# A change to a kernel

A Trainium2 kernel in raw Bass. Each change is traced through the code before it is run; then its result is given, and at the end why.

## The inputs

From the reference program:

~~~python
D_MODEL = 2048
BATCH = 1
SEQ = 512
DEPTH = 1
DEC_BATCH = 8
DEC_SEQ = 8
PAST_LEN = 2048
PAGE_SIZE = 128
ATT_WIDTH = D_MODEL // 2
SSM_WIDTH = D_MODEL - ATT_WIDTH
HEAD_DIM = 128
N_ATT_HEADS = ATT_WIDTH // HEAD_DIM
SSM_GROUP = 16
N_SSM_GROUPS = SSM_WIDTH // SSM_GROUP
SSM_STATE = 64
D_FF = 4 * D_MODEL
Q_BLOCK = 128
ALPHA = (2 * DEPTH) ** 0.25
BETA = (8 * DEPTH) ** -0.25
LN_EPS = 1e-5
N_MOD = 6
IN_COLS = 3 * ATT_WIDTH + N_ATT_HEADS + SSM_WIDTH
SCALE = HEAD_DIM ** -0.5
FORGET_BIAS_LO = 2.0
FORGET_BIAS_HI = 10.0
kernel_name = "fox_s5_parallel_heads_deepnorm_adaln_step"
~~~

The reference program's inputs, by name, type and shape:

~~~text
x_prompt: float32 [1, 512, 2048]
x_sample: float32 [8, 8, 2048]
c_prompt: float32 [1, 2048]
c_sample: float32 [8, 2048]
cache_k: float32 [1, 160, 128, 8, 128]
cache_v: float32 [1, 160, 128, 8, 128]
cache_logf: float32 [1, 160, 128, 8]
state_ssm_re: float32 [1, 8, 64, 64]
state_ssm_im: float32 [1, 8, 64, 64]
page_table: int32 [8, 16]
w_ada: float32 [1, 2048, 12288]
b_ada: float32 [1, 12288]
w_in: float32 [1, 2048, 4104]
b_f: float32 [1, 8]
w_o: float32 [1, 2048, 2048]
a_re: float32 [1, 64, 64]
a_im: float32 [1, 64, 64]
log_dt: float32 [1, 64]
b_re: float32 [1, 64, 64, 16]
b_im: float32 [1, 64, 64, 16]
c_re: float32 [1, 64, 16, 64]
c_im: float32 [1, 64, 16, 64]
d_skip: float32 [1, 64, 16]
w_glu: float32 [1, 64, 16, 32]
b_glu: float32 [1, 64, 32]
ln1_g: float32 [1, 2048]
ln1_b: float32 [1, 2048]
w_up: float32 [1, 2048, 8192]
w_down: float32 [1, 8192, 2048]
ln2_g: float32 [1, 2048]
ln2_b: float32 [1, 2048]
~~~

## The kernel

This version passes the check below. Parts that the changes do not touch are left out, as marked.

~~~python
import math
from contextlib import ExitStack
import concourse.bass as bass
from concourse import mybir
ALU = mybir.AluOpType
ACT = mybir.ActivationFunctionType
AX = mybir.AxisListType
F32 = mybir.dt.float32
F32R = mybir.dt.float32r
I32 = mybir.dt.int32
P = 128
D = 2048
KC = D // P
SEQ = 512
NB = 8
NQ = 8
NS = NB * NQ
NT = SEQ // P
# ... lines 19 to 26 left out
GC = 16
NST = 64
T = 8
NCH = SEQ // T
NJ = NCH + NB
GP = G // 2
# ... lines 33 to 48 left out
CW = 512
LAG = 3
class Own:
    def __init__(self, eng, sem):
        self.eng, self.sem, self.n = eng, sem, 0
    def __call__(self, ins):
        ins.then_inc(self.sem, 1)
        self.n += 1
        self.eng.wait_ge(self.sem, self.n)
# ... lines 58 to 61 left out
def program(nc, a, o):
    with ExitStack() as ctx:
# ... lines 64 to 71 left out
        REUSED = {"page0": ("ada_full0", 176), "page1": ("ada_full1", 176), "page2": ("ada_full2", 176),
# ... lines 73 to 78 left out
                  "d_const": ("hsel", 1), "totl": ("lf_e", 1), "offs": ("f_acc", 1), "D": ("lg", 1),
                  "D_out": ("v_out", 64), "exp": ("p_T", 32), "pt_t": ("p_t", 32), "pt_ev": ("kout", 8),
                  "o_n": ("kturn", 8), "o_T": ("tokT", 3), "o_ev": ("lfT", 1), "z2": ("lfo", 1),
                  "mix_hi": ("X_re", 16), "mix_lo": ("X_im", 16), "mix_lo_v": ("silu", 1), "x1": ("X_t", 16), "r_hi": ("X_T", 16),
                  "r_lo": ("s_acc", 16), "r_sq": ("S_ev", 16), "y_row": ("y_acc", 16), "y_out": ("gelu", 16),
                  "y_acc2": ("glu", 16), "qz0": ("gain", 1), "qz": ("powers", 1), "draw0": ("bb", 1),
# ... lines 85 to 91 stand in the diff
            return REUSED[name][1] if name in REUSED else 0
        def S(name):
            if name in REUSED:
                name = REUSED[name][0]
            if name not in sems:
                sems[name] = ctx.enter_context(nc.semaphore(name))
            return sems[name]
# ... lines 99 to 117 left out
        mv = const("mv", [P, 2])
# ... lines 119 to 124 left out
        soft = const("soft", [P, 8])
        pages = const("pages", [1, NB * PAGES], I32)
        pageid = const("pageid", [P, 1], I32)
        m8 = const("m8", [P, T])
# ... lines 129 to 147 left out
        u_d = scratch("u_d", (AW, T, NJ))
# ... lines 149 to 160 left out
        ust = at("ust", [P, 4, T, NCH], R0 + 53248)
# ... lines 162 to 197 left out
        def split_dve(e, g, gl):
            e.wait_ge(S("w_hi"), g + 1)
            nc.vector.tensor_tensor(wlo[gl % NW][:, :, :], rawt(g)[:, :, :],
                                    whi[gl % NW][:, :, :].bitcast(F32), ALU.subtract).then_inc(S("w_lo"), 1)
        def load_w(e, g, gl, src, first):
            if raw_before(g) is not None:
                e.wait_ge(S("w_lo"), raw_before(g) + 1)
            e.dma_start(rawt(g)[:, :, :], src.rearrange("(k p) n -> p k n", p=P)).then_inc(raw_count(g)[0], 16)
        def pe_chunk(e, c, g0, gl0, kinds, nk, hi, lo, sm, free, after=None, need=None, close=True, end=None,
                     tiles=range(TILES), where=bank):
            for gi in range(nk // GK if end is None else end):
                e.wait_ge(S("w_lo"), g0 + gi + 1)
                hw, lw = whi[(gl0 + gi) % NW], wlo[(gl0 + gi) % NW]
                for k2 in range(GK):
                    k = gi * GK + k2
                    for t in tiles:
# ... lines 214 to 219 left out
                        if t < NT and kinds == "w":
                            n = slice(t * P, t * P + P)
# ... lines 222 to 224 left out
                        elif t < NT:
                            n = slice(t * P, t * P + P)
# ... lines 227 to 238 left out
        def norm_dve(e, own, name, src, t, wait, rnd=0, dst=None, st=None):
# ... lines 240 to 244 left out
            if st is None:
                for i in range(4):
                    ins = nc.vector.bn_stats(stats[0:r, i, :], src[0:r, i * 512:i * 512 + 512])
                own(ins)
                st = stats[0:r, :, :]
            own(nc.vector.bn_aggr(mv[0:r, :], st.rearrange("p a b -> p (a b)")))
            nc.vector.tensor_scalar(rstd[0:r, 0:1], mv[0:r, 1:2], EPS, None, ALU.add).then_inc(S(name + "_var"), 1)
            e.wait_ge(S(name + "_std"), n)
            own(nc.vector.reciprocal(rstd[0:r, 1:2], rstd[0:r, 0:1]))
            dst = src[0:r, :] if dst is None else dst
            return nc.vector.tensor_scalar(dst, src[0:r, :], mv[0:r, 0:1], rstd[0:r, 1:2],
                                           ALU.subtract, ALU.mult)
# ... lines 257 to 262 left out
        def norm2_act(e, t, rnd):
            r = tile_rows(t)
            v = (rstd[0:r, 0:1], soft[0:r, 6:7])[rnd - 1]
# ... lines 266 to 270 left out
        def turn_pe(e, name, src, t, rnd=0, only=None):
            e.wait_ge(S(name + "_xn"), TILES * rnd + t + 1)
            for i, (tt, q) in enumerate(GROUPS):
# ... lines 274 to 278 left out
                if t < NT:
                    for b in range(4):
                        mm = nc.tensor.transpose(acc[:, b * P:b * P + P],
                                                 src[:, (4 * q + b) * P:(4 * q + b + 1) * P], ident[:, :])
                else:
                    for b in range(8):
                        mm = nc.tensor.transpose(acc[:, b * NS:b * NS + NS],
                                                 src[0:NS, (8 * q + b) * P:(8 * q + b + 1) * P], ident[0:NS, 0:NS])
                mm.then_inc(S(name + "_turn"), 1)
        def turn_keep(e, t):
            for i, (tt, q) in enumerate(GROUPS):
# ... lines 290 to 292 left out
                if t < NT:
                    dst, src = xv[:, 4 * q:4 * q + 4, t * P:t * P + P], ps[4 + 2 * (i % 2)][:, :].rearrange(
                        "p (k n) -> p k n", k=4)
                else:
                    dst, src = xsv[:, 8 * q:8 * q + 8, :], ps[4 + 2 * (i % 2)][:, :].rearrange("p (k n) -> p k n", k=8)
                nc.scalar.activation(dst, src, ACT.Copy).then_inc(S("a_val"), 1)
        def modulate(e, own, j):
# ... lines 300 to 306 left out
            ks = slice(4 * j, 4 * j + 4)
            shape = [P, 4, NB, NQ]
            v = xsv[:, ks, :].rearrange("p k (b q) -> p k b q", b=NB)
            sc = modT[:, KC + 4 * j:KC + 4 * j + 4, 1:1 + NB].unsqueeze(3).to_broadcast(shape)
            sh = modT[:, ks, 1:1 + NB].unsqueeze(3).to_broadcast(shape)
            own(nc.vector.tensor_tensor(v, v, sc, ALU.mult))
            nc.vector.tensor_tensor(v, v, sh, ALU.add).then_inc(S("m_val"), 1)
            for k in (4 * j + 1, 4 * j + 3):
                e.wait_ge(S("m_hi"), k + j + 1)
                nc.vector.tensor_tensor(xlo[:, k, :], xv[:, k, :], xhi[:, k, :].bitcast(F32),
                                        ALU.subtract).then_inc(S("m_low"), 1)
            e.wait_ge(S("m_hi"), 5 * j + 5)
            nc.vector.tensor_tensor(xsm[:, ks, NS:2 * NS], xsv[:, ks, :], xsm[:, ks, 0:NS].bitcast(F32),
                                    ALU.subtract).then_inc(S("m_low"), 1)
        def modulate_high(e, j):
# ... lines 322 to 325 left out
            ks = slice(4 * j, 4 * j + 4)
            nc.scalar.activation(xsm[:, ks, 0:NS], xsv[:, ks, :], ACT.Copy).then_inc(S("m_hi"), 1)
        def modulate_low(e, k):
            e.wait_ge(S("m_hi"), k + k // 4 + 1)
            nc.gpsimd.tensor_tensor(xlo[:, k, :], xv[:, k, :], xhi[:, k, :].bitcast(F32),
                                    ALU.subtract).then_inc(S("m_lo"), 1)
        def turn_rows(e, own, name, shift):
            for i, (t, q) in enumerate(GROUPS):
# ... lines 334 to 341 left out
                sh = modT[:, shift * KC + 8 * q:shift * KC + 8 * q + 8, 1:1 + NB]
                own(nc.vector.tensor_tensor(vv, ps[turn_bank(i)][:, :].rearrange("p (k b q) -> p k b q", k=8, b=NB),
                                            sc.unsqueeze(3).to_broadcast(shape), ALU.mult))
                nc.vector.tensor_tensor(vv, vv, sh.unsqueeze(3).to_broadcast(shape),
# ... lines 346 to 368 left out
        def turn_pool(e, name, i):
            e.wait_ge(S(name + "_hi"), i + 1)
            nc.gpsimd.tensor_tensor(turn_dst(i, 1), turn_src(i), turn_dst(i, 0).bitcast(F32),
                                    ALU.subtract).then_inc(S(name + "_lo"), 1)
# ... lines 373 to 403 left out
        def gate_dma(e, ev):
            kind, m = ev
# ... lines 406 to 432 left out
        def ada_event_pe(e, ev):
            kind, m = ev
            i = gate_index(m)
            if kind == "turn":
                e.wait_ge(S("ada_g"), m + 1)
                e.wait_ge(S("ada_m"), m)
                done = sum(1 for k in range(ADA1, m) if gate_index(k) is not None)
                if done:
                    e.wait_ge(S("gate_row"), done)
# ... lines 442 to 449 left out
        def ada_slot(e, x):
# ... lines 451 to 464 left out
            ev = ada_events(x)
# ... lines 466 to 480 left out
        def p_sp(e):
# ... lines 482 to 489 left out
            for i, src in enumerate([qs_d, o["k_sample"][0].rearrange("b q h d -> (b q) (h d)"), us_d]):
                e.dma_start(tok[:, i, :], src).then_inc(S("tok_in"), 16)
# ... lines 492 to 516 left out
        def p_pool(e):
# ... lines 518 to 522 left out
            for k in range(8):
                e.dma_start(u_d[k * P:k * P + P, :, NCH:NJ], usb[:, k, :, :]).then_inc(S("usb_out"), 16)
# ... lines 525 to 528 left out
            for t in range(NT):
                e.wait_ge(S("kout"), 2 * t + 2)
                e.dma_start(o["k_prompt"][0, 0, t * P:t * P + P].rearrange("s h d -> s (h d)"),
                            kout[t][:, :]).then_inc(S(f"k_out{t % 2}"), 16)
# ... lines 533 to 538 left out
            sh = [P, GP, GC]
# ... lines 540 to 549 left out
            e.wait_ge(S("cc"), 2)
            for i in range(2):
                done = ("Y_re", "Y_im")[i]
                for k in range(2):
                    gs = slice(GH * k, GH * k + GH)
                    sh = [P, GH, T, GC]
# ... lines 556 to 561 left out
                    nc.gpsimd.tensor_tensor(y, y, ytmp[:, :, :, :], (ALU.add, ALU.subtract)[i]).then_inc(S(done), 1)
                    e.wait_ge(S(done), k + 1)
        def p_pe(e):
# ... lines 565 to 601 left out
            def values(h):
                e.wait_ge(S("p_T"), 4 * h + 4)
                if h >= 1:
                    e.wait_ge(S("cc"), 2)
# ... lines 606 to 652 left out
        def p_dve(e):
# ... lines 654 to 665 left out
            nc.vector.tensor_tensor(nhl[lo, :], nraw[lo, :], nhl[lo, :].bitcast(F32), ALU.subtract).then_inc(
# ... lines 667 to 710 left out
        def p_act(e):
# ... lines 712 to 742 left out
            for h in range(H):
# ... lines 744 to 754 left out
                if h == 1:
                    for i in range(2):
# ... lines 757 to 759 left out
                        nc.scalar.activation(cc[:, i], cT, ACT.Copy, scale=(1.0, -1.0)[i]).then_inc(S("cc"), 1)
                if h == H - 1:
                    e.wait_ge(S("powers"), 1)
                    nc.scalar.activation(ps[3][:, :], PR[:, :, :, :].rearrange("p i g t -> p (i g t)"), ACT.Copy).then_inc(
                        S("prp"), 1)
# ... lines 765 to 767 left out
        zs_d = scratch("zs_d", (AW, T, NJ))
        GH = GP // 2
        NX = GP // 2
        Y = [at(f"Y{i}", [P, GP, T + 1, GC], W0 + 18432 * i) for i in range(2)]
        Sj = at("Sj", [P, NJ, 2, GP], W0 + 36864)
        ytmp = at("ytmp", [P, GH, T, GC], W0 + 36864)
# ... lines 774 to 778 left out
        Hd = at("Hd", [P, 2, GP, NJ], W0 + 92160)
        craw = at("craw", [P, 2, 4, P], W0 + 36864)
        Kst = at("Kst", [32, GP, T * GC], W0 + 92160)
# ... lines 782 to 784 left out
        Xn = [at(f"Xn{i}", [P, 2, 2, T, GC], W0 + (73728, 94208)[i]) for i in range(2)]
        XT = [at(f"XT{i}", [P, 4, P], W0 + 87552 + 2048 * i) for i in range(2)]
        xtmp = at("xtmp", [P, 2, T, GC], W0 + 121344)
        xtmp2 = at("xtmp2", [P, 2, T, GC], W0 + 119296)
        wbd = at("wbd", [P, 8, 2, P], W0 + 110592)
        zg = at("zg", [P, 8, T * NJ], W0 + 55296)
        Hst = at("Hst", [P, NCH + 1, 2, GP], R0 + 16384)
        bb = at("bb", [P, 2, GP, GC], W0 + 111104)
        bt = at("bt", [P, 2, GP, GC], W0 + 40960)
        cc = at("cc", [P, 2, GP, GC], W0 + 115200)
        Mb = [at(f"Mb{i}", [P, 8, P], R0 + 33280 + 4096 * i) for i in range(3)]
        P9 = at("P9", [P, T + 1, 2, GP], R0 + 49664)
        PR = at("PR", [P, 2, GP, T], R0 + 56064)
        hs = at("hs", [P, 2, NB, GP], R0 + 47616)
        prm = at("prm", [P, 16, GP], R0 + 51968)
        rt = at("rt", [P, 2, 2, GP], R0 + 54016)
# ... lines 801 to 809 left out
        L16 = at("L16", [P, 2, GP], R0 + 60416)
        L32 = at("L32", [P, 2, GP], R0 + 60672)
        h0r = at("h0r", [P, 2, 2, P], R0 + 16384)
        hout = at("hout", [P, 2, 3, P], W0 + 118784)
        zr = at("zr", [P, 8, T, NJ], R0 + 16384)
        XP = 8
        GLN = T * NJ // 2
# ... lines 817 to 822 left out
        GK0 = GW + NX - 2
# ... lines 824 to 878 left out
        def s_sp(e):
# ... lines 880 to 889 left out
            e.dma_start(kpad_d.rearrange("g c w -> (g c) w").rearrange("(p x) w -> p x w", p=P)[:, :, 0:112],
                        zt[:, :, :]).then_inc(S("k_out"), 16)
            for g in range(GW + 8, GR):
                adw_load(e, g)
            e.wait_ge(S("k_out"), 16)
            e.wait_ge(S("s_acc"), NX)
            e.wait_ge(S("X_im"), NX)
# ... lines 897 to 901 left out
            e.dma_start(kpad_d.rearrange("(gp r) c w -> (r c) gp w", r=2)[:, :, 112:240], Kst[:, :, :]).then_inc(
                S("k_out"), 16)
            e.wait_ge(S("ada_used"), NGC * ADA - 4)
            e.wait_ge(S("k_out"), 32)
            def z_store(q):
                e.wait_ge(S("gelu"), 4 * q + 4)
                for t in range(T):
# ... lines 909 to 915 left out
            for b in range(8):
# ... lines 917 to 920 left out
                for s in range(T):
                    w = (T - 1 - s) * GC
# ... lines 923 to 955 left out
        def s_pe(e):
# ... lines 957 to 967 left out
            def inputs(b):
# ... lines 969 to 971 left out
                if b >= 2:
                    e.wait_ge(S("S_ev"), b - 1)
# ... lines 974 to 982 left out
            for b in range(NX):
                if b + 1 < NX:
# ... lines 985 to 999 left out
            for b in range(8):
                if b >= 2:
                    e.wait_ge(S("K_ev"), b - 1)
                for q in range(4):
                    gp = 4 * b + q
                    acc = ps[6 + b % 2]
                    nc.tensor.matmul(acc[0:32, q * P:q * P + P], Kbd[:, 0, gp, :], Y[0][:, gp, 0:T, :], start=True,
# ... lines 1007 to 1009 left out
                    mm = nc.tensor.matmul(acc[0:32, q * P:q * P + P], Kbd[:, 1, gp, :], Y[1][:, gp, 0:T, :],
# ... lines 1011 to 1018 left out
            e.wait_ge(S("scan_end"), B("scan_end") + 1)
            for g in range(GR, GR + 4):
                adw_pe(e, g)
            e.wait_ge(S("ada_g"), ADA - 1)
            e.wait_ge(S("ada_m"), ADA - 1)
            def states():
                e.wait_ge(S("hs"), 1)
                for i in range(2):
                    for k in range(2):
                        nc.tensor.transpose(ps[0][:, (2 * i + k) * P:(2 * i + k + 1) * P],
# ... lines 1029 to 1035 stand in the diff
                if b >= 2:
                    e.wait_ge(S("gelu"), 2 * b - 2)
                for q in range(4):
                    gp = 4 * b + q
                    acc = [ps[2 + 2 * (b % 2) + r][:, q * NJ:q * NJ + NJ] for r in range(2)]
                    for r in range(2):
                        nc.tensor.matmul(acc[r], Mb[b % 3][:, 2 * q + r, :], U[:, 2 * gp + r, :], start=True,
                                         stop=False)
                    for i in range(2):
                        for r in range(2):
                            rp = slice(r * 64, r * 64 + 64)
                            mm = nc.tensor.matmul(acc[r], Y[i][rp, gp, 1:T + 1, :], Hd[rp, i, gp, :], start=False,
# ... lines 1048 to 1074 left out
                if b % 2 == 1 and b >= 3:
                    gates(b // 2 - 1)
            gates(3)
        def s_pool(e):
            own = owns["pool"]
            p_done(e)
            e.dma_start(pageid[:, :], a["page_table"].rearrange("b (k o) -> (b k) o", o=1)).then_inc(S("pageid"), 16)
# ... lines 1082 to 1089 stand in the diff
                                 a["cache_logf"][0].rearrange("n s h -> n (s h)"),
                                 bass.IndirectOffsetOnAxis(ap=pageid[:, 0:1], axis=0)).then_inc(S("lf_in"), 16)
            e.wait_ge(S("ada_used"), NGC * ADA)
            nc.gpsimd.memset(wbd[:, 4:8, :, :], 0.0).then_inc(S("wbd0"), 1)
            nc.gpsimd.memset(one[:, :], 1.0).then_inc(S("one"), 1)
            e.wait_ge(S("D"), B("D") + 1)
            e.dma_start(d_d[:, :, :], pre[:, :, :]).then_inc(S("D_out"), 16)
# ... lines 1097 to 1099 left out
        def x_part(e, own, b):
            gs = slice(2 * b, 2 * b + 2)
            sh = [P, 2, T, GC]
            side = b < XP
            tab = ps[3][:, :].rearrange("p (i g t) -> p i g t", i=2, g=GP) if side else PR
            pr, pi = (tab[:, k, gs, :].unsqueeze(3).to_broadcast(sh) for k in (0, 1))
            mid = [ps[2][:, i * 256:i * 256 + 256].rearrange("p (q t c) -> p q t c", q=2, t=T) if side else
                   (xtmp, xtmp2)[i][:, :, :, :] for i in (0, 1)]
            br, bi = (bb[:, k, gs, :].unsqueeze(2).to_broadcast(sh) for k in (0, 1))
# ... lines 1109 to 1117 left out
            nc.vector.tensor_tensor(xr_, xr_, mid[0], ALU.subtract).then_inc(S("X_re"), 1)
# ... lines 1119 to 1134 left out
        (LDT, ARE, AIM, ARD, ANG, MAG, RED, K0, SIN, COS, DEN, NR_, KRE, KIM, T1, T2) = (
            prm[:, i, :] for i in range(16))
        LR, LI = P9[:, 1, 0, :], P9[:, 1, 1, :]
        V = nc.vector
# ... lines 1139 to 1169 left out
        def prm_gain(e, own):
# ... lines 1171 to 1174 left out
            own(V.memset(P9[:, 0, 0, :], 1.0))
            own(V.memset(P9[:, 0, 1, :], 0.0))
# ... lines 1177 to 1185 left out
            own(V.tensor_tensor(KIM, KIM, T2, ALU.subtract))
            V.tensor_tensor(KIM, KIM, DEN, ALU.mult).then_inc(S("gain"), 1)
            e.wait_ge(S("gain"), 1)
        def prm_powers(e, own):
            for k in range(2, T + 1):
                sh = [P, 2, GP]
                V.tensor_tensor(rt[:, 0], P9[:, k - 1], LR.unsqueeze(1).to_broadcast(sh), ALU.mult)
                own(V.tensor_tensor(rt[:, 1], P9[:, k - 1], LI.unsqueeze(1).to_broadcast(sh), ALU.mult))
                V.tensor_tensor(P9[:, k, 0], rt[:, 0, 0], rt[:, 1, 1], ALU.subtract)
                own(V.tensor_tensor(P9[:, k, 1], rt[:, 0, 1], rt[:, 1, 0], ALU.add))
# ... lines 1196 to 1201 stand in the diff
            V.tensor_reduce(selj[:, :], ident[:, :].rearrange("p (j i) -> p i j", j=4), AX.X, ALU.add).then_inc(
                S("selj"), 1)
            e.wait_ge(S("bb"), 1)
            e.wait_ge(S("prp"), B("prp") + 1)
            x_part(e, own, 0)
            e.wait_ge(S("p_acc"), H - 1)
            x_part(e, own, 1)
            p_done(e)
            for b in range(2, NX):
# ... lines 1211 to 1216 left out
            e.wait_ge(S("Y_im"), 2)
            e.wait_ge(S("eye16"), 1)
            e.wait_ge(S("Kbd"), 1)
            dsh = [32, GP, 32]
            V.tensor_tensor(dd[:, :, :], ident[0:32, 0:32].unsqueeze(1).to_broadcast(dsh),
                            d32[:, :].unsqueeze(2).to_broadcast(dsh), ALU.mult).then_inc(S("s_prm"), 1)
# ... lines 1223 to 1299 stand in the diff
            own(V.tensor_tensor(hs[:, 0], hs[:, 0], Sj[:, NCH:NJ, 0, :], ALU.add))
            own(V.tensor_tensor(hs[:, 1], hs[:, 1], Sj[:, NCH:NJ, 1, :], ALU.add))
            hw = prm[:, 0:8, :]
            own(V.tensor_tensor(hw, h0[:, 1], l8i, ALU.mult))
            own(V.tensor_tensor(hs[:, 0], hs[:, 0], hw, ALU.subtract))
            own(V.tensor_tensor(hw, h0[:, 0], l8i, ALU.mult))
            V.tensor_tensor(hs[:, 1], hs[:, 1], hw, ALU.add).then_inc(S("hs"), 1)
            e.wait_ge(S("h_T"), 1)
            e.wait_ge(S("X_im"), NX)
# ... lines 1309 to 1319 left out
            V.tensor_tensor(pre[:, :, :], offs[:, :].unsqueeze(2).to_broadcast([P, H, PAGE]), pre[:, :, :],
                            ALU.subtract).then_inc(S("D"), 1)
# ... lines 1322 to 1329 left out
        def s_act(e):
            p_done(e)
            def state_inputs(b):
# ... lines 1333 to 1336 left out
                nc.scalar.activation(Sj[:, :, :, 2 * b:2 * b + 2].rearrange("p j i q -> p q i j"),
                                     ps[b % 2][:, 0:4 * NJ].rearrange("p (q i j) -> p q i j", q=2, i=2),
                                     ACT.Copy).then_inc(S("S_ev"), 1)
            for b in range(NX):
# ... lines 1341 to 1351 left out
            state_inputs(NX - 1)
            for b in range(8):
                e.wait_ge(S("K_acc"), b + 1)
                nc.scalar.activation(Kst[:, 4 * b:4 * b + 4, :], ps[6 + b % 2][0:32, :].rearrange(
                    "p (q w) -> p q w", q=4), ACT.Copy).then_inc(S("K_ev"), 1)
                if b in K_PART:
                    adw_part(e, K_PART[b])
                if b in K_MOD:
# ... lines 1360 to 1365 stand in the diff
            for i in range(2):
                nc.scalar.activation(Hd[:, i, :, 0:NCH].rearrange("p g (a b) -> p g a b", b=2)[:, :, :, 0],
                                     Hst[:, 0:NCH, i, :].rearrange("p (a b) g -> p g a b", b=2)[:, :, :, 0],
                                     ACT.Copy).then_inc(S("Hd"), 1)
            adw_part(e, ADA - 1)
            def sigmoids(q):
# ... lines 1372 to 1390 left out
        RING = 12
# ... lines 1392 to 1429 left out
        def cache_pages(e, ns):
            loads = page_list()
            e.wait_ge(S("pages_in"), 16)
            for n in ns:
# ... lines 1434 to 1437 left out
                if k < PAGES:
                    c = b * PAGES + k
                    r = e.value_load(pages[0:1, c:c + 1], min_val=0, max_val=NPOOL - 1)
                    dst, src = pg[n % RING][:, :], a[cache][0][bass.ds(r, 1)].rearrange("o p h d -> (o p) (h d)")
                else:
                    dst, src = pg[n % RING][0:NQ, :], o["v_sample"][0, b].rearrange("q h d -> q (h d)")
                e.dma_start(dst, src).then_inc(S(f"page{n % RING}"), 16)
# ... lines 1445 to 1448 left out
        def d_pool(e):
# ... lines 1450 to 1453 left out
            for r in (0, 32):
                own(nc.gpsimd.tensor_copy(
                    sel[r:r + H, :].rearrange("h (j x) -> h j x", j=4)[:, :, 0:2 * NQ].rearrange(
                        "h j (a q) -> h j a q", a=2),
                    ident[r:r + H, r:r + H].rearrange("h (a j) -> h j a", a=2).unsqueeze(3).to_broadcast(
# ... lines 1459 to 1474 left out
        def bias(e, b):
# ... lines 1476 to 1488 left out
            lo = slice(32, 32 + H)
            nc.gpsimd.tensor_tensor(dhl[lo, :], draw[lo, :], dhl[lo, :].bitcast(F32), ALU.subtract).then_inc(
                S("d_lo"), 1)
        def d_pe(e):
# ... lines 1493 to 1509 left out
            def score(i):
# ... lines 1511 to 1517 left out
                cols = slice(i % KG * 512, i % KG * 512 + 512)
# ... lines 1519 to 1525 left out
                if i % KG == KG - 1:
# ... lines 1527 to 1529 left out
                    cols = slice(b * NQ, b * NQ + NQ)
# ... lines 1531 to 1590 left out
        def kt_evac(e, i, odd):
            if i >= 2:
                e.wait_ge(S("s_done"), B("s_done") + i - 1)
            for h in range(odd, H, 2):
                e.wait_ge(S("kturn_d"), B("kturn_d") + H * i + h + 1)
                if odd:
# ... lines 1597 to 1619 left out
        def d_dve(e):
# ... lines 1621 to 1624 left out
            for half in range(2):
                hs4 = slice(4 * half, 4 * half + 4)
# ... lines 1627 to 1712 left out
        feps = at("feps", [P, 1], FIN0 + 160)
# ... lines 1714 to 1773 left out
        def f_sp(e):
# ... lines 1775 to 1783 left out
            for i, t in enumerate(FT):
                dst = (o["y_prompt"][0, t * P:t * P + P] if t < NT else o["y_sample"].rearrange("b q d -> (b q) d"))
                for half in range(2):
                    cs = slice(half * (D // 2), (half + 1) * (D // 2))
                    e.wait_ge(S("y_row"), B("y_row") + 2 * i + half + 1)
                    e.dma_start(dst[:, cs], yt[0:tile_rows(t), t, cs]).then_inc(S("out"), 16)
            e.wait_ge(S("out"), 32 * TILES)
        def stream(e, split, chunks, evac, after=None):
# ... lines 1792 to 1808 left out
        def last_low(e, x):
            e.wait_ge(S("w_hi"), FG + FS.index(x) + 1)
            nc.vector.tensor_tensor(FLO[x][:, :, :], raw[(FG + x) % NR][:, :, :], FHI[x][:, :, :].bitcast(F32),
                                    ALU.subtract).then_inc(S("w_lo"), 1)
# ... lines 1813 to 1816 left out
        def f_pool(e):
# ... lines 1818 to 1824 left out
            def rows_in(x):
# ... lines 1826 to 1829 left out
                for t in (TA, TB)[x // 4]:
                    src = x_p[t * P:t * P + P, cs] if t < NT else x_s[:, cs]
                    e.dma_start(xr[n % 2][t][0:tile_rows(t), :], src).then_inc(S(f"row_in{n % 2}"), 16)
# ... lines 1833 to 1844 left out
            e.dma_start(brow[1][:, :], a["ln1_b"][:, D // 2:].to_broadcast([P, D // 2])).then_inc(S("gb_in"), 16)
            e.dma_start(grow[:, :], a["ln1_g"].to_broadcast([P, D])).then_inc(S("gb_in"), 16)
            e.dma_start(brow[0][:, :], a["ln1_b"][:, 0:D // 2].to_broadcast([P, D // 2])).then_inc(S("gb_in"), 16)
# ... lines 1848 to 1869 left out
            def last_rows():
# ... lines 1871 to 1873 left out
                e.dma_start(g2row[0][:, :], gate_prompt(1, slice(0, D))).then_inc(S("g2_in"), 16)
                e.dma_start(g2row[1][0:NS, :], gate_sample(1, slice(0, D))).then_inc(S("g2_in"), 16)
                e.dma_start(grow2[:, :], a["ln2_g"].to_broadcast([P, D])).then_inc(S("last_in"), 16)
                e.dma_start(brow2[:, :], a["ln2_b"].to_broadcast([P, D])).then_inc(S("last_in"), 16)
            for f in range(NF):
# ... lines 1879 to 1882 left out
                for i, t in enumerate(RT):
                    e.wait_ge(S("r_hi"), B("r_hi") + 4 * f + i + 1)
                    nc.gpsimd.tensor_tensor(rlo[f % 2][:, t, :], rv[f % 2][:, t, :],
                                            rhi[f % 2][:, t, :].bitcast(F32), ALU.subtract).then_inc(S("r_lo"), 1)
        def mix_part(i, lo):
            if i < 4:
                ks = slice(4 * i, 4 * i + 4)
                dst = (xhi, xlo)[lo][:, ks, :]
# ... lines 1891 to 1894 left out
            dst = xsm[:, 8 * i - 32:8 * i - 24, lo * NS:lo * NS + NS]
# ... lines 1896 to 1898 left out
        def mix_high(e, parts):
            for i in parts:
                dst, src = mix_part(i, 0)
                nc.scalar.activation(dst, src, ACT.Copy).then_inc(S("mix_hi"), 1)
        def mix_low(e, eng, parts, done):
            for i in parts:
                e.wait_ge(S("mix_hi"), B("mix_hi") + i + 1)
                dst, src = mix_part(i, 1)
                eng.tensor_tensor(dst, src, mix_part(i, 0)[0].bitcast(F32), ALU.subtract).then_inc(S(done), 1)
# ... lines 1908 to 1910 left out
        def f_act(e):
# ... lines 1912 to 1927 left out
            def xn_act(t):
                r = tile_rows(t)
                e.wait_ge(S("a_nb"), t + 1)
                nc.scalar.activation(xn2[0:r, :], yt[0:r, t, :], ACT.Identity, scale=soft[0:r, 6:7],
                                     bias=soft[0:r, 7:8]).then_inc(S("a_xn"), 1)
# ... lines 1933 to 2010 left out
            def deviation(i):
                r = tile_rows(FT[i])
                e.wait_ge(S("fin_m"), B("fin_m") + i + 1)
                if i == 0:
                    e.wait_ge(S("feps"), B("feps") + 1)
# ... lines 2016 to 2018 left out
                nc.scalar.activation(fstd[0:r, i % 2:i % 2 + 1], fsq[0:r, i % 2:i % 2 + 1], ACT.Sqrt, scale=1.0 / D,
                                     bias=feps[0:r, :]).then_inc(S("fin_std"), 1)
# ... lines 2021 to 2146 left out
        def f_dve(e):
# ... lines 2148 to 2161 left out
            def ln1(t):
# ... lines 2163 to 2169 left out
                V.tensor_scalar(rstd[0:r, 0:1], mv[0:r, 1:2], EPS, None, ALU.add).then_inc(S("a_var"), 1)
# ... lines 2171 to 2181 left out
            def ln3(t):
# ... lines 2183 to 2190 left out
                V.tensor_scalar(soft[0:r, 6:7], soft[0:r, 5:6], EPS, None, ALU.add).then_inc(S("a_var"), 1)
# ... lines 2192 to 2243 left out
            def evac_f(ch):
# ... lines 2245 to 2264 left out
                for t in (3, 4, 0, 1, 2):
                    y = yt[0:tile_rows(t), t, cs]
                    src = ps[bank(t, c)][0:tile_rows(t), :]
# ... lines 2268 to 2271 left out
                    if f == NF - 2:
                        e.wait_ge(S("gated"), 4)
                        e.wait_ge(S("g2_in"), B("g2_in") + 32)
                        if t < 4:
                            v = x1g[t % 2][:, :]
                            V.tensor_tensor(v, src, g2row[0][:, cs], ALU.mult).then_inc(S(f"out{t}"), 1)
                            e.wait_ge(S(f"out{t}"), c + 1)
                            own(V.tensor_tensor(y, y, v, ALU.add))
                        else:
                            V.tensor_tensor(csm[:, :], csm[:, :], src, ALU.add).then_inc(S("csum"), 1)
# ... lines 2282 to 2295 left out
                V.tensor_copy(soft[:, 2:3], mv[:, 0:1]).then_inc(S("y_acc2"), 1)
            def split_f(g):
                if g in TURN_AT:
                    f = TURN_AT[g]
                    e.wait_ge(S("rs_hi"), f + 1)
                    V.tensor_tensor(rsm[f % 2][:, :, NS:], ps[bank(0, up_chunk(f))][:, 0:4 * NS].rearrange(
                        "p (k n) -> p k n", k=4), rsm[f % 2][:, :, 0:NS].bitcast(F32), ALU.subtract).then_inc(
# ... lines 2303 to 2314 left out
            V.memset(feps[:, :], EPS).then_inc(S("feps"), 1)
# ... lines 2316 to 2322 left out
            def last_sum(i, n):
# ... lines 2324 to 2327 left out
                src = ps[fin_bank(t, n)][0:r, :]
                if i == 0 and n == 0:
                    e.wait_ge(S("y_acc2"), B("y_acc2") + 4 * (NF - 1) - 1)
                if t == NT:
                    v = (csm, csu)[n % 2][:, :]
                    e.wait_ge(S("csf"), n + 1)
                    V.tensor_tensor(v, v, src, ALU.add).then_inc(S("fin_out"), 1)
# ... lines 2335 to 2338 left out
                    V.tensor_copy(soft[:, 2:3], mv[:, 0:1]).then_inc(S("fin_y"), 1)
# ... lines 2340 to 2344 left out
                V.tensor_tensor(v, src, g2row[0][:, cs], ALU.mult).then_inc(S("fin_out"), 1)
                e.wait_ge(S("fin_out"), 4 * i + n + 1)
                V.tensor_tensor(y, y, v, ALU.add).then_inc(S("fin_y"), 1)
            def centre(i):
# ... lines 2349 to 2357 left out
                V.scalar_tensor_tensor(znorm[i % 2][0:r, :], yt[0:r, t, :], fmean[0:r, i % 2:i % 2 + 1],
                                       grow2[0:r, :], ALU.add, ALU.mult).then_inc(S("fin_z"), 1)
            def finish(i):
# ... lines 2361 to 2363 left out
                e.wait_ge(S("fin_z"), B("fin_z") + i + 1)
# ... lines 2365 to 2414 left out
        def _(e):
            own = owns["pool"] = Own(e, S("pool_own"))
            def load_x(t):
# ... lines 2418 to 2421 left out
                src = x_p[t * P:t * P + P, :] if t < NT else x_s
                e.dma_start(xrow[t % 3][0:tile_rows(t), :], src).then_inc(S(f"x_in{t % 3}"), 16)
# ... lines 2424 to 2454 left out
            nc.gpsimd.tensor_tensor(wfl[:, :, 0:H], wfr[:, :, :], wfh[:, :, 0:H].bitcast(F32),
                                    ALU.subtract).then_inc(S("wf"), 1)
# ... lines 2457 to 2460 left out
            for c, (kind, col, half) in enumerate(PJ):
                hs = slice(half * CW, half * CW + CW)
                e.wait_ge(S("csum"), c + 1)
                dst = {"q": qs_d, "u": us_d, "k": o["k_sample"][0].rearrange("b q h d -> (b q) (h d)"),
                       "v": o["v_sample"][0].rearrange("b q h d -> (b q) (h d)")}[kind]
                e.dma_start(dst[:, hs], csum[c % 2][:, :]).then_inc(S(f"csum_out{c % 2}"), 16)
                if kind == "u":
                    for t in range(NT):
                        e.wait_ge(S(f"out{t}"), c + 1)
                        r0 = half * CW + t * P
                        e.dma_start(u_d[r0:r0 + P, :, 0:NCH], ust[:, t, :, :]).then_inc(S("ust_out"), 16)
# ... lines 2472 to 2484 left out
        def evac(c, t, eng, kind, half):
            src = ps[bank(t, c)]
            if kind in "qk":
                dst = (qT if kind == "q" else kT)[:, half * 4 + t, :]
            elif kind == "u":
                dst = ust[:, t, :, :]
                src = src[:, :].rearrange("p (j s) -> p s j", s=T)
            else:
                dst = vtok[:, t, half * CW:half * CW + CW]
            if kind != "u":
                src = src[:, :]
# ... lines 2496 to 2580 left out
        def _(e):
# ... lines 2582 to 2597 left out
            def ready(k):
                e.wait_ge(S("m_lo"), k // 2 + 1)
                e.wait_ge(S("m_low"), 3 * (k // 4) + 3)
# ... lines 2601 to 2628 left out
            done = 0
# ... lines 2630 to 2654 left out
            e.wait_ge(S("wf"), 1)
# ... lines 2656 to 2780 left out
    arrays, ins, outs = {}, {}, {}
# ... lines 2782 to 2784 left out
        ins[name] = nc.dram_tensor(f"in_{name}", x.shape, mybir.dt.from_np(x.dtype), kind="ExternalInput").ap()
# ... lines 2786 to 2790 left out
~~~

## The check

Each version is built for the chip and then run in the instruction-level simulator with its race detector on. The run must end, and the outputs must be finite and agree with the reference within bounds. A version can fail by a data race, a semaphore race, a deadlock, NaN or inf, wrong values, a read of memory that it has not written, or a refusal by the build. The simulator fills memory that was never written with NaN and refuses most reads of bytes that still belong to an earlier tile.

## Change 1, to the kernel above

~~~diff
--- before.py
+++ after.py
@@ -85,7 +85,7 @@
                   "raw_full3": ("k_out", 32), "raw_full4": ("zg_in", 64), "raw_full5": ("adb_full2", 816),
                   "p_sum": ("scT", 1), "selj": ("lf_l", 1), "x1_in": ("wf_in", 16), "g2_in": ("gb_in", 48), "fin_q": ("sig", 16),
                   "fin_std": ("s_prm", 1), "fin_m": ("K_ev", 8), "fin_s": ("K_acc", 8), "fin_y": ("m_val", 20),
-                  "fin_z": ("h_T", 1), "feps": ("wf", 1), "prp": ("cc", 2), "hst": ("cc", 3), "scan_end": ("cc", 4)}
+                  "fin_z": ("h_T", 1), "feps": ("wf", 1), "prp": ("cc", 2), "scan_in": ("m_low", 12), "hst_p": ("m_lo", 8), "hst": ("cc", 3), "scan_end": ("cc", 4)}
         sems = {}
         owns = {}
         def B(name):
@@ -1029,7 +1029,7 @@
                                             hs[:, i, 4 * k:4 * k + 4, :].rearrange("p b g -> p (b g)"), ident[:, :])
                     mm = nc.tensor.transpose(ps[1][0:GP, i * P:i * P + P], Hst[:, NCH, i, :], ident[:, :])
                 mm.then_inc(S("h_T"), 1)
-            e.wait_ge(S("Hd"), 4)
+            e.wait_ge(S("Hd"), 6)
             e.wait_ge(S("S_ev"), NX)
             def outputs(b):
                 e.wait_ge(S(f"M_in{b % 3}"), 128 * (b // 3) + 128)
@@ -1082,8 +1082,15 @@
             e.dma_start(pages[:, :], a["page_table"].rearrange("(o b) k -> o (b k)", o=1)).then_inc(S("pages_in"), 16)
             nc.gpsimd.memset(zt[:, :, :], 0.0).then_inc(S("zt"), 1)
             nc.gpsimd.memset(Kbd[:, :, :, :], 0.0).then_inc(S("Kbd0"), 1)
+            e.wait_ge(S("scan_in"), B("scan_in") + 1)
+            e.wait_ge(S("S_ev"), NX)
+            scan_states(own, nc.gpsimd, GQ, rq, "hst_p")
+            e.wait_ge(S("hst_p"), B("hst_p") + 1)
+            odd = scan_odd(own, nc.gpsimd, GQ, "hst_p")
             e.wait_ge(S("K_acc"), 8)
+            e.wait_ge(S("k_out"), 32)
             e.wait_ge(S("s_acc"), NX)
+            odd_out(nc.gpsimd, GQ, odd)
             nc.gpsimd.memset(wbd[:, 0:4, :, :], 0.0).then_inc(S("wbd0"), 1)
             e.wait_ge(S("pageid"), 16)
             e.indirect_dma_start(lfr[:, :, :].rearrange("p s h -> p (s h)"), None,
@@ -1196,6 +1203,61 @@
             for s in range(T):
                 ins = V.tensor_copy(PR[:, :, :, s], P9[:, T - 1 - s])
             ins.then_inc(S("powers"), 1)
+        GV, GQ = slice(0, 22), slice(22, GP)
+        rq = prm[:, 8:12, :].rearrange("p (a i) g -> p a i g", a=2)
+        def times(own, eng, dst, src, lr, li, tmp):
+            for i in (0, 1):
+                ins = eng.tensor_tensor(tmp[:, :, i], src[:, :, i], lr, ALU.mult)
+            own(ins)
+            own(eng.tensor_tensor(dst, dst, tmp, ALU.add))
+            for i in (0, 1):
+                ins = eng.tensor_tensor(tmp[:, :, i], src[:, :, 1 - i], li, ALU.mult)
+            own(ins)
+            eng.tensor_tensor(dst[:, :, 0], dst[:, :, 0], tmp[:, :, 0], ALU.subtract)
+            own(eng.tensor_tensor(dst[:, :, 1], dst[:, :, 1], tmp[:, :, 1], ALU.add))
+        def pairs(gs):
+            return (Sj[:, 0:NCH, :, gs].rearrange("p (a b) i g -> p a b i g", b=2)[:, :, b] for b in (0, 1))
+        def power(tab, n, gs):
+            return (tab[:, i, gs].unsqueeze(1).to_broadcast([P, n, gs.stop - gs.start]) for i in (0, 1))
+        def scan_states(own, eng, gs, r, done):
+            HC, HQ = NCH // 2, NCH // 4
+            ev, od = pairs(gs)
+            f8r, f8i = power(P9[:, T], HC, gs)
+            times(own, eng, od, ev, f8r, f8i, Hst[:, 33:33 + HC, :, gs])
+            o1, o3 = (Sj[:, 0:NCH, :, gs].rearrange("p (a b) i g -> p a b i g", b=4)[:, :, b] for b in (1, 3))
+            w16r, w16i = power(L16, HQ, gs)
+            times(own, eng, o3, o1, w16r, w16i, Hst[:, 33:33 + HQ, :, gs])
+            l32r, l32i = power(L32, 2, gs)
+            r = r[:, :, :, gs]
+            for j in range(0, NCH, 4):
+                eng.tensor_tensor(r[:, 0], Hst[:, j, :, gs], l32r, ALU.mult)
+                own(eng.tensor_tensor(r[:, 1], Hst[:, j, :, gs], l32i, ALU.mult))
+                own(eng.tensor_tensor(r[:, 0], r[:, 0], Sj[:, j + 3, :, gs], ALU.add))
+                eng.tensor_tensor(Hst[:, j + 4, 0, gs], r[:, 0, 0], r[:, 1, 1], ALU.subtract)
+                own(eng.tensor_tensor(Hst[:, j + 4, 1, gs], r[:, 0, 1], r[:, 1, 0], ALU.add))
+            h4, h2 = (Hst[:, 0:NCH, :, gs].rearrange("p (a b) i g -> p a b i g", b=4)[:, :, b] for b in (0, 2))
+            eng.tensor_tensor(h2[:, :, 0], h4[:, :, 0], w16r, ALU.mult)
+            eng.tensor_tensor(o3[:, :, 0], h4[:, :, 1], w16i, ALU.mult)
+            eng.tensor_tensor(h2[:, :, 1], h4[:, :, 1], w16r, ALU.mult)
+            own(eng.tensor_tensor(o3[:, :, 1], h4[:, :, 0], w16i, ALU.mult))
+            own(eng.tensor_tensor(h2, h2, o1, ALU.add))
+            own(eng.tensor_tensor(h2[:, :, 1], h2[:, :, 1], o3[:, :, 1], ALU.add))
+            eng.tensor_tensor(h2[:, :, 0], h2[:, :, 0], o3[:, :, 0], ALU.subtract).then_inc(S(done), 1)
+        def scan_odd(own, eng, gs, done):
+            ev, od = pairs(gs)
+            f8r, f8i = power(P9[:, T], NCH // 2, gs)
+            he, ho = (Hst[:, 0:NCH, :, gs].rearrange("p (a b) i g -> p a b i g", b=2)[:, :, b] for b in (0, 1))
+            eng.tensor_tensor(ho[:, :, 0], he[:, :, 0], f8r, ALU.mult)
+            eng.tensor_tensor(od[:, :, 0], he[:, :, 1], f8i, ALU.mult)
+            eng.tensor_tensor(ho[:, :, 1], he[:, :, 1], f8r, ALU.mult).then_inc(S(done), 1)
+            own(eng.tensor_tensor(od[:, :, 1], he[:, :, 0], f8i, ALU.mult))
+            own(eng.tensor_tensor(ho, ho, ev, ALU.add))
+            return ho, od
+        def odd_out(eng, gs, odd):
+            ho, od = odd
+            hodd = Hd[:, :, gs, 0:NCH].rearrange("p i g (a b) -> p i b a g", b=2)
+            eng.tensor_tensor(hodd[:, 1, 1], ho[:, :, 1], od[:, :, 1], ALU.add).then_inc(S("Hd"), 1)
+            eng.tensor_tensor(hodd[:, 0, 1], ho[:, :, 0], od[:, :, 0], ALU.subtract).then_inc(S("Hd"), 1)
         def s_dve(e):
             own = owns["dve"]
             V = nc.vector
@@ -1223,77 +1285,26 @@
             e.wait_ge(S("prm_T"), 2)
             nc.vector.tensor_copy(h0[:, :, :, :].rearrange("p i b g -> p (i b g)"), ps[2][:, :]).then_inc(
                 S("prm_ev"), 1)
+            own(V.memset(Hst[:, 0, :, :], 0.0))
+            sh = [P, 2, GP]
+            for dst, src in ((L16, P9[:, T]), (L32, L16)):
+                sr, si = (src[:, i, :].unsqueeze(1).to_broadcast(sh) for i in (0, 1))
+                V.tensor_tensor(rt[:, 0], src[:, :, :], sr, ALU.mult)
+                own(V.tensor_tensor(rt[:, 1], src[:, :, :], si, ALU.mult))
+                V.tensor_tensor(dst[:, 0], rt[:, 0, 0], rt[:, 1, 1], ALU.subtract)
+                own(V.tensor_tensor(dst[:, 1], rt[:, 0, 1], rt[:, 1, 0], ALU.add))
+            V.tensor_copy(soft[:, 0:1], mv[:, 0:1]).then_inc(S("scan_in"), 1)
+            e.wait_ge(S("scan_in"), B("scan_in") + 1)
             e.wait_ge(S("prm_ev"), 2)
             e.wait_ge(S("S_ev"), NX)
-            own(V.memset(Hst[:, 0, :, :], 0.0))
-            sh = [P, 2, GP]
-            l8r, l8i = (P9[:, T, i, :].unsqueeze(1).to_broadcast(sh) for i in (0, 1))
-            V.tensor_tensor(rt[:, 0], P9[:, T], l8r, ALU.mult)
-            own(V.tensor_tensor(rt[:, 1], P9[:, T], l8i, ALU.mult))
-            V.tensor_tensor(L16[:, 0], rt[:, 0, 0], rt[:, 1, 1], ALU.subtract)
-            own(V.tensor_tensor(L16[:, 1], rt[:, 0, 1], rt[:, 1, 0], ALU.add))
-            HC = NCH // 2
-            ev, od = (Sj[:, 0:NCH].rearrange("p (a b) i g -> p a b i g", b=2)[:, :, b] for b in (0, 1))
-            full = [P, HC, GP]
-            f8r, f8i = (P9[:, T, i, :].unsqueeze(1).to_broadcast(full) for i in (0, 1))
-            tmp = Hst[:, 33:33 + HC]
-            for i in (0, 1):
-                ins = V.tensor_tensor(tmp[:, :, i], ev[:, :, i], f8r, ALU.mult)
-            own(ins)
-            own(V.tensor_tensor(od, od, tmp, ALU.add))
-            for i in (0, 1):
-                ins = V.tensor_tensor(tmp[:, :, i], ev[:, :, 1 - i], f8i, ALU.mult)
-            own(ins)
-            V.tensor_tensor(od[:, :, 0], od[:, :, 0], tmp[:, :, 0], ALU.subtract)
-            own(V.tensor_tensor(od[:, :, 1], od[:, :, 1], tmp[:, :, 1], ALU.add))
-            l16r, l16i = (L16[:, i].unsqueeze(1).to_broadcast(sh) for i in (0, 1))
-            V.tensor_tensor(rt[:, 0], L16[:, :], l16r, ALU.mult)
-            own(V.tensor_tensor(rt[:, 1], L16[:, :], l16i, ALU.mult))
-            V.tensor_tensor(L32[:, 0], rt[:, 0, 0], rt[:, 1, 1], ALU.subtract)
-            own(V.tensor_tensor(L32[:, 1], rt[:, 0, 1], rt[:, 1, 0], ALU.add))
-            HQ = NCH // 4
-            o1, o3 = (Sj[:, 0:NCH].rearrange("p (a b) i g -> p a b i g", b=4)[:, :, b] for b in (1, 3))
-            wide = [P, HQ, GP]
-            w16r, w16i = (L16[:, i].unsqueeze(1).to_broadcast(wide) for i in (0, 1))
-            tmp = Hst[:, 33:33 + HQ]
-            for i in (0, 1):
-                ins = V.tensor_tensor(tmp[:, :, i], o1[:, :, i], w16r, ALU.mult)
-            own(ins)
-            own(V.tensor_tensor(o3, o3, tmp, ALU.add))
-            for i in (0, 1):
-                ins = V.tensor_tensor(tmp[:, :, i], o1[:, :, 1 - i], w16i, ALU.mult)
-            own(ins)
-            V.tensor_tensor(o3[:, :, 0], o3[:, :, 0], tmp[:, :, 0], ALU.subtract)
-            own(V.tensor_tensor(o3[:, :, 1], o3[:, :, 1], tmp[:, :, 1], ALU.add))
-            l32r, l32i = (L32[:, i].unsqueeze(1).to_broadcast(sh) for i in (0, 1))
-            for j in range(0, NCH, 4):
-                V.tensor_tensor(rt[:, 0], Hst[:, j], l32r, ALU.mult)
-                own(V.tensor_tensor(rt[:, 1], Hst[:, j], l32i, ALU.mult))
-                own(V.tensor_tensor(rt[:, 0], rt[:, 0], Sj[:, j + 3], ALU.add))
-                V.tensor_tensor(Hst[:, j + 4, 0], rt[:, 0, 0], rt[:, 1, 1], ALU.subtract)
-                own(V.tensor_tensor(Hst[:, j + 4, 1], rt[:, 0, 1], rt[:, 1, 0], ALU.add))
-            h4, h2 = (Hst[:, 0:NCH].rearrange("p (a b) i g -> p a b i g", b=4)[:, :, b] for b in (0, 2))
-            V.tensor_tensor(h2[:, :, 0], h4[:, :, 0], w16r, ALU.mult)
-            V.tensor_tensor(o3[:, :, 0], h4[:, :, 1], w16i, ALU.mult)
-            V.tensor_tensor(h2[:, :, 1], h4[:, :, 1], w16r, ALU.mult)
-            own(V.tensor_tensor(o3[:, :, 1], h4[:, :, 0], w16i, ALU.mult))
-            own(V.tensor_tensor(h2, h2, o1, ALU.add))
-            own(V.tensor_tensor(h2[:, :, 1], h2[:, :, 1], o3[:, :, 1], ALU.add))
-            V.tensor_tensor(h2[:, :, 0], h2[:, :, 0], o3[:, :, 0], ALU.subtract).then_inc(S("hst"), 1)
+            scan_states(own, V, GV, rt, "hst")
             e.wait_ge(S("hst"), B("hst") + 1)
-            he, ho = (Hst[:, 0:NCH].rearrange("p (a b) i g -> p a b i g", b=2)[:, :, b] for b in (0, 1))
-            V.tensor_tensor(ho[:, :, 0], he[:, :, 0], f8r, ALU.mult)
-            V.tensor_tensor(od[:, :, 0], he[:, :, 1], f8i, ALU.mult)
-            V.tensor_tensor(ho[:, :, 1], he[:, :, 1], f8r, ALU.mult).then_inc(S("scan_end"), 1)
-            own(V.tensor_tensor(od[:, :, 1], he[:, :, 0], f8i, ALU.mult))
-            own(V.tensor_tensor(ho, ho, ev, ALU.add))
+            odd = scan_odd(own, V, GV, "scan_end")
             e.wait_ge(S("K_acc"), 8)
             e.wait_ge(S("k_out"), 32)
             e.wait_ge(S("s_acc"), NX)
             V.tensor_copy(Hd[:, :, :, NCH:NJ], h0[:, :, :, :].rearrange("p i b g -> p i g b"))
-            hodd = Hd[:, :, :, 0:NCH].rearrange("p i g (a b) -> p i b a g", b=2)
-            V.tensor_tensor(hodd[:, 1, 1], ho[:, :, 1], od[:, :, 1], ALU.add).then_inc(S("Hd"), 1)
-            V.tensor_tensor(hodd[:, 0, 1], ho[:, :, 0], od[:, :, 0], ALU.subtract).then_inc(S("Hd"), 1)
+            odd_out(V, GV, odd)
             l8r, l8i = (P9[:, T, i, :].unsqueeze(1).to_broadcast([P, NB, GP]) for i in (0, 1))
             for i in range(2):
                 own(V.tensor_tensor(hs[:, i], h0[:, i], l8r, ALU.mult))
@@ -1360,6 +1371,7 @@
                     adw_mod(e, K_MOD[b])
             adw_mod(e, ADA - 2)
             e.wait_ge(S("hst"), B("hst") + 1)
+            e.wait_ge(S("hst_p"), B("hst_p") + 1)
             e.wait_ge(S("K_acc"), 8)
             e.wait_ge(S("k_out"), 32)
             e.wait_ge(S("s_acc"), NX)
~~~

### Trace

1. The hunks, in order.
 - REUSED gains `"scan_in": ("m_low", 12)` and `"hst_p": ("m_lo", 8)`.
 - PE waits for `Hd` at 6 instead of 4.
 - Pool gains waits on `scan_in`, `S_ev`, `hst_p` and `k_out`, a scan over groups 22..31, and two `Hd` increments.
 - New helpers `times`, `pairs`, `power`, `scan_states`, `scan_odd`, `odd_out`; slices `GV`=0:22 and `GQ`=22:32; scratch `rq` = prm rows 8..11.
 - DVE moves the Hst row 0 memset and the L16 and L32 arithmetic ahead of its `prm_ev` and `S_ev` waits, signals `scan_in`, and scans groups 0..21 only.
 - ACT also waits for `hst_p`.

2. Do the bases agree with the carriers? `m_low` is incremented in `modulate` for two k plus one sample split, so 3 per j, and 12 over j=0..3. `ready` waits for `3 * (k // 4) + 3`, at most 12. DVE takes the odd k, leaving eight even k to `modulate_low` on Pool; `ready` waits `k // 2 + 1`, at most 8. So scan_in is met at 13 and hst_p at 9. Whether a left-out REUSED line also sits on these carriers, or on `Hd`, cannot be read.

3. Is hst_p ambiguous, since `scan_odd` increments the same name? Pool makes value 9 on the last instruction of `scan_states`, waits for 9, and only then issues the instruction that makes 10. Pool is the only source in this phase. ACT waiting for 9 can be met only after the states are written. On DVE the two names stay `hst` (cc, 4) and `scan_end` (cc, 5), as before.

4. The early memset: `Hst[:, 0, :, :]` is R0+16384..16640, and `h0r` starts at R0+16384 too. Could it wipe h0r before PE transposes it? The line just above is `e.wait_ge(S("prm_T"), 2)`, after which DVE copies `ps[2]`, the transposed h0, to `h0`. The transposes that read h0r have therefore ended, as far as the printed lines show. The memset needs nothing from that copy. No other printed buffer of this phase lies there until `zr`.

5. The L16/L32 loop, first trip: rt[:,0] and rt[:,1] are P9[:,T] times its real and imaginary parts, `own` waits, L16 is written, `own` waits. Second trip: src is L16, complete, and rt is overwritten after its readers ended. L16 is R0+60416..60672 and L32 ends at 60928: no overlap. None of this reads Sj or h0, so moving it ahead of the two waits loses nothing. The `scan_in` copy follows the last `own`, so at 13 P9, L16, L32 and Hst row 0 are all done. It writes `soft[:, 0:1]`; readers of that column in left-out lines are unseen, though `soft` is written by similar marker copies elsewhere.

6. Pool scan: are all inputs ordered? Sj is written by ACT with `S_ev`; Pool waits NX=16. The wait `scan_in` covers the rest. Scratch rq: rows 8..11 are SIN, COS, DEN, NR_, used by DVE setup that ended before scan_in. Later DVE takes `hw = prm[:, 0:8, :]`, rows 0..7. Disjoint.

7. Byte disjointness between DVE and Pool: in the scans every Hst and Sj access carries gs as last dimension; DVE touches columns 0..21 and Pool 22..31. DVE's rt is a separate buffer at R0+54016, where prm ends (51968+2048). The final reads `Sj[:, NCH:NJ]` are rows 64..71, which the scan never writes.

8. The Pool scan by hand. `times` on od: tmp is Hst rows 33..64, both halves written and waited by `own`, od += tmp, waited, tmp rewritten, then subtract and add, waited. The unsignalled first half precedes the signalled one on a strict FIFO queue. Could the Q7 cores be out of step? The Trainium skill's GPSIMD page warns only where an instruction reads partitions another core wrote. Here each partition reads its own, and true dependencies have `own` waits besides. Second `times`: tmp rows 33..48.
 Loop j=0: reads row 0 (zero), writes rq, adds Sj row 3, writes Hst row 4. j=32: reads row 32, writes row 36. j=60: reads row 60, adds Sj row 63, writes row 64, the final one. Row 64 held tmp earlier, all consumed by then. Both rq halves are written before they are read.
 The h2 part: h2 and o3 complete at the `own`; the last subtract signals.

9. `scan_odd` overwrites od, which includes o3, whose last reader is that signalling subtract; the wait on hst_p closes it. It writes odd Hst rows 1..63. ACT reads only `[:, :, :, 0]`, the even rows, at the same time. No overlap.

10. `odd_out` writes Hd, W0+92160, on top of Kst, and near Xn1 (94208). Pool waits `K_acc` 8, `k_out` 32 and `s_acc` NX first, the same conditions as DVE. The Kst store is the second 16 of k_out, issued after the first 16 was waited for by SP, so 32 means the store has landed.

11. Who reads Pool's results? ACT's even copies wait hst_p. PE waits `Hd` ≥ 6: ACT 2, DVE 2, Pool 2, the total, so any order of increments means all. `states()` transposes `Hst[:, NCH]`, including Pool's columns, after `hs` alone, which is DVE's. Could PE read columns 22..31 too soon? The function is defined before `e.wait_ge(S("Hd"), 6)`, which follows the definition directly; any call comes after it on PE, and Pool's Hd increments follow its row 64 write. Closed by that wait. `zr`, over Hst, depends on gelu outputs, which follow that same wait.

12. Deadlock? Pool now holds wbd0, lf_in and the rest behind scan_in and k_out 32. scan_in needs prm_T, X parts, Y_im, Kbd0: all earlier on Pool or elsewhere. k_out 32 needs SP, K_ev and PE's K loop; printed waits there name none of Pool's delayed signals. Lines 897 to 901 on SP are left out. PE's `scan_end` needs DVE's half only, and DVE waits for nothing of Pool's scan.

13. Legality: operands are SBUF, fp32, on Pool tensor_tensor, so no PSUM operand. Slicing groups prevents merging i and g, giving a, i, g: three free dimensions. `x_part` has `bb[...].unsqueeze(2)` with g, t, c, also three that cannot merge, on DVE, and Pool's Y products in p_pool use [P, GH, T, GC]. hodd[:,1,1] has two. Names such as GQ and rq are resolved when the engine functions run; a rebinding in left-out lines is unseen.

14. Weighing: nothing printed gives a fault. The arithmetic per group is unchanged, so values should match. The riskiest new access is PE's read of Hst row 64 in Pool's columns, closed by `e.wait_ge(S("Hd"), 6)`; next is the early memset over h0r, closed by `prm_T` at 2. Remaining risk is in unseen reuse of semaphores. The forecast is a pass.

Verdict before the run: it passes the check (chance of passing: 82 in 100).

### Result

The version passed the check. It also gave the right result on a Trainium2 chip.

## Why change 1 passed

A near version failed with a data race:

~~~text
RaceCondition: Single-core race (core 0)
READ(Hst_152) without proper synchronization with prior op WRITE(Hst_152) which is Pool instruction #99, but this READ is only synchronized with Pool instructions through #95.
Prior Instruction I-5737 :  PL TensorTensor wait:S[pool_own]>=26 out=[dt.float32@Hst_152_set+2134:[[4160, 128], [64, 32], [1, 10]]] in=[dt.float32@Sj_131_set+54:[[4608, 128], [128, 32], [1, 10]], dt.float32@P9_159_set+566:[[576, 128], [0, 32], [1, 10]]] op=AluOpType.mult 
[cut]
~~~

From that version to this one:

~~~diff
--- before.py
+++ after.py
@@ -1372,5 +1372,5 @@
             adw_mod(e, ADA - 2)
             e.wait_ge(S("hst"), B("hst") + 1)
-            e.wait_ge(S("hst_p"), 1)
+            e.wait_ge(S("hst_p"), B("hst_p") + 1)
             e.wait_ge(S("K_acc"), 8)
             e.wait_ge(S("k_out"), 32)
~~~

The place where the near version broke is ACT's new wait before copying even rows of `Hst` into `Hd`. Columns 22..31 are now written by Pool, so `hst` from DVE no longer covers them. In the kernel before the change DVE wrote all columns, and `e.wait_ge(S("hst"), B("hst") + 1)` alone was enough.

`hst_p` is the alias `("m_lo", 8)`. `modulate_low` raises that semaphore for the eight k that DVE does not take, so it stands at 8 before the scan. `e.wait_ge(S("hst_p"), B("hst_p") + 1)` therefore asks for 9, which only the last instruction of Pool's `scan_states` makes.

The near version waited for 1, a value the earlier phase had already passed, so the wait ordered nothing of the scan. Its message names a Pool write to `Hst` at element 2134, which is 33·64 + 22: row 33, first Pool column. The `P9` operand at 566 is 8·64 + 32 + 22, so this is the imaginary product in the first `times`. The reader is cut from the message; it is likely ACT's even-row copy, since the differing line stands before it. The read was ordered only through Pool #95, before #99.

The rule, from the code: a wait on a reused semaphore must add its base.

The trace in hindsight. Steps 2, 3 and 11 decided it: base 8, target 9, and "ACT's even copies wait hst_p". The trace ranked PE's read of row 64 as riskiest; the near version failed over the wait that steps 2 and 3 had checked. One clause of step 12 is too wide: "DVE waits for nothing of Pool's scan" holds only for direct waits. DVE's `e.wait_ge(S("h_T"), 1)` needs PE's `states()`, which runs after `Hd` at 6 and so after Pool's two increments. This makes no cycle in the printed lines, since DVE gives `scan_in`, its own `Hd` increments and `hs` before that wait.

Steps 2, 5, 12 and 13 left unseen lines open: other aliases, readers of `soft`, SP lines and rebinding of `GQ` or `rq`. The simulator pass settles these for the simulated run, and the chip separately gave the right result.

To carry over. When part of a scan moves to another engine and its done signal is an alias of a used semaphore, check that each consumer waits for the base plus the new count, since a bare count may already be met by the earlier phase.
